# A change to a kernel

A Trainium2 kernel in Tile. Each change is traced through the code before it is run; then its result is given, and at the end why.

## The inputs

From the reference program:

~~~python
D_MODEL = 1024
BATCH = 1
SEQ = 2048
DEPTH = 1
PLE_DIM = 256
MLA_HEADS = 4
QK_NOPE_DIM = 128
QK_ROPE_DIM = 64
QK_HEAD_DIM = QK_NOPE_DIM + QK_ROPE_DIM
V_HEAD_DIM = 128
Q_LORA_RANK = 256
KV_LORA_RANK = 128
ROPE_THETA = 10000.0
MLA_WIDTH = MLA_HEADS * V_HEAD_DIM
Q_BLOCK = 128
MLSTM_HEADS = 4
MLSTM_HEAD_DIM = 128
MLSTM_WIDTH = MLSTM_HEADS * MLSTM_HEAD_DIM
CONV_WIDTH = 4
CHUNK = 64
D_MIX = MLA_WIDTH + MLSTM_WIDTH
IN_SIZES = (Q_LORA_RANK, KV_LORA_RANK, QK_ROPE_DIM, MLSTM_WIDTH, MLSTM_WIDTH, MLSTM_WIDTH, MLSTM_WIDTH, MLSTM_HEADS, MLSTM_HEADS)
D_IN = sum(IN_SIZES)
D_FF = ((8 * D_MODEL + 3 * 256 - 1) // (3 * 256)) * 256
EPS = 1e-6
kernel_name = "hymba_mla_mlstm_layer"
_drawn_inputs = setup_inputs
def setup_inputs(seed: int = 0) -> dict:
    key = jax.random.key(seed)
    ks = jax.random.split(key, 26)
    f32 = jnp.float32
    def nrm(k, shape, scale):
        return jax.random.normal(k, shape, f32) * scale
    def gain(k, shape):
        return 1.0 + 0.05 * jax.random.normal(k, shape, f32)
    L = DEPTH
    x = nrm(ks[0], (BATCH, SEQ, D_MODEL), 1.0)
    p = nrm(ks[1], (DEPTH, BATCH, SEQ, PLE_DIM), 1.0)
    offset = jax.random.randint(ks[2], (BATCH, 1), 0, 1024, dtype=jnp.int32)
    positions = (offset + jnp.arange(SEQ, dtype=jnp.int32)[None, :]).astype(jnp.int32)
    return {
        "x": x,
        "p": p,
        "positions": positions,
        "attn_pre_norm": gain(ks[3], (L, D_MODEL)),
        "attn_post_norm": gain(ks[4], (L, D_MODEL)),
        "w_in": nrm(ks[5], (L, D_MODEL, D_IN), D_MODEL ** -0.5),
        "q_norm": gain(ks[6], (L, Q_LORA_RANK)),
        "kv_norm": gain(ks[7], (L, KV_LORA_RANK)),
        "w_uq": nrm(ks[8], (L, Q_LORA_RANK, MLA_HEADS * QK_HEAD_DIM), Q_LORA_RANK ** -0.5),
        "w_ukv": nrm(ks[9], (L, KV_LORA_RANK, MLA_HEADS * (QK_NOPE_DIM + V_HEAD_DIM)), KV_LORA_RANK ** -0.5),
        "conv_w": nrm(ks[10], (L, CONV_WIDTH, 2 * MLSTM_WIDTH), CONV_WIDTH ** -0.5),
        "conv_b": nrm(ks[11], (L, 2 * MLSTM_WIDTH), 0.02),
        "gate_bias_i": nrm(ks[12], (L, MLSTM_HEADS), 0.1),
        "gate_bias_f": 3.0 + nrm(ks[13], (L, MLSTM_HEADS), 0.5),
        "mlstm_norm": gain(ks[14], (L, MLSTM_WIDTH)),
        "w_out": nrm(ks[15], (L, D_MIX, D_MODEL), D_MIX ** -0.5),
        "ffn_pre_norm": gain(ks[16], (L, D_MODEL)),
        "ffn_post_norm": gain(ks[17], (L, D_MODEL)),
        "w_gate": nrm(ks[18], (L, D_MODEL, D_FF), D_MODEL ** -0.5),
        "w_up": nrm(ks[19], (L, D_MODEL, D_FF), D_MODEL ** -0.5),
        "w_down": nrm(ks[20], (L, D_FF, D_MODEL), D_FF ** -0.5),
        "w_ple_proj": nrm(ks[21], (L, PLE_DIM, D_MODEL), PLE_DIM ** -0.5),
        "w_ple_gate": nrm(ks[22], (L, D_MODEL, D_MODEL), D_MODEL ** -0.5),
    }
def setup_inputs(seed=0):
    import zlib
    import numpy as np
    out = dict(_drawn_inputs(seed))
    spreads = {}
    factors = {'q_norm': 7.204,
     'kv_norm': 4.168,
     'conv_b': 28.607,
     'gate_bias_i': 200.0,
     'gate_bias_f': 30.832,
     'mlstm_norm': 8.0}
    for name, (base, spread) in spreads.items():
        noise = np.random.default_rng([zlib.crc32(name.encode()), seed]).standard_normal(out[name].shape)
        drawn = base * np.exp(spread * noise) if base else spread * noise
        out[name] = __import__('jax').numpy.asarray(drawn.astype(out[name].dtype))
    for name, factor in factors.items():
        out[name] = (out[name] * factor).astype(out[name].dtype)
    return out
~~~

## The kernel

This version passes the check below. Parts that the changes do not touch are left out, as marked.

~~~python
import math
from contextlib import ExitStack
import concourse.bass as bass
import concourse.tile as tile
from concourse import mybir
F32 = mybir.dt.float32
F32R = mybir.dt.float32r
I32 = mybir.dt.int32
AF = mybir.ActivationFunctionType
ALU = mybir.AluOpType
AX = mybir.AxisListType
PSUM = bass.MemoryType.PSUM
DRAM = bass.MemoryType.DRAM
P = 128
D = 1024
T = 2048
TB = 512
NB = T // TB
KD = D // P
DFF = 2816
KF = DFF // P
PLE = 256
H = 4
EPS = 1e-6
QK_SCALE = 192.0 ** -0.5
DH_SCALE = 128.0 ** -0.5
NEG = -1e30
MAGIC_RSQRT = float(0x5F3759DF)
MAGIC_ROUND = 12582912.0
def two_pi_parts():
    import numpy as np
    from fractions import Fraction
    pi = Fraction("3.14159265358979323846264338327950288419716939937510582097494459")
    rest, parts = 2 * pi, []
    for _ in range(6):
        e = math.floor(math.log2(float(rest)))
        step = Fraction(2) ** (e - 10)
        part = (rest // step) * step
        parts.append(float(part))
        rest -= part
    return parts
class Layer:
    def __init__(self, ctx, tc, a):
        self.ctx, self.tc, self.nc, self.a = ctx, tc, tc.nc, a
        self.later = []
    def pool(self, stack, name, bufs=1, space=None):
        kw = {} if space is None else {"space": space}
        return stack.enter_context(self.tc.tile_pool(name=name, bufs=bufs, **kw))
    def setup(self):
# ... lines 50 to 52 left out
        def const(name, shape):
            t = c.tile(shape, F32, name=name)
            nc.scalar.dma_start(out=t, in_=a[name])
            return t
# ... lines 57 to 60 left out
        self.ones = c.tile([P, P], F32, name="ones")
        nc.vector.memset(self.ones, 1.0)
        R = H * T // P
        self.cols = c.tile([P, 3, R], F32, name="g_cols")
        self.dec = c.tile([P, R], F32, name="g_dec")
        self.rmean = {}
        for n in (1024, 256, 128):
            self.rmean[n] = c.tile([P, 1], F32, name=f"rmean{n}")
            nc.vector.memset(self.rmean[n], 1.0 / n)
        dt = self.dram.tile
        self.lat_raw = [dt([3, P, TB], F32, name=f"lat_raw{b}") for b in range(NB)]
        self.lat = [dt([3, P, TB], F32, name=f"lat{b}") for b in range(NB)]
        self.kg = dt([72, T], F32, name="kg")
        self.qk = [dt([8, P, 2 * TB], F32, name=f"qk{i}") for i in range(2)]
        self.vT = [dt([H, P, 2 * TB], F32, name=f"vT{i}") for i in range(2)]
        self.so = [dt([H, P, 2 * TB], F32, name=f"so{i}") for i in range(2)]
        self.q_n = [dt([H, P, TB], F32, name=f"q_n{b}") for b in range(NB)]
        self.k_n = [dt([H, P, TB], F32, name=f"k_n{b}") for b in range(NB)]
        self.v_n = [dt([4, P, H * P], F32, name=f"v_n{b}") for b in range(NB)]
        self.q_r = [dt([2, P, TB], F32, name=f"q_r{b}") for b in range(NB)]
        self.k_r = [dt([64, TB], F32, name=f"k_r{b}") for b in range(NB)]
        self.mix = [dt([2 * H, P, TB], F32, name=f"mix{b}") for b in range(NB)]
        self.y1 = [dt([KD, P, TB], F32, name=f"y1_{b}") for b in range(NB)]
        self.h1 = [dt([KD, P, TB], F32, name=f"h1_{b}") for b in range(NB)]
        self.hf = [dt([KF, P, TB], F32, name=f"hf{b}") for b in range(NB)]
        self.y2 = [dt([KD, P, TB], F32, name=f"y2_{b}") for b in range(NB)]
        self.pj = [dt([KD, P, TB], F32, name=f"pj{b}") for b in range(NB)]
        self.f = [dt([KD, P, TB], F32, name=f"f{b}") for b in range(NB)]
        self.u = [dt([KD, P, TB], F32, name=f"u{b}") for b in range(2)]
        self.h2 = [dt([KD, P, TB], F32, name=f"h2_{b}") for b in range(NB)]
    def tt(self, eng, out, x, y, op):
        (self.nc.gpsimd if eng == "pool" else self.nc.vector).tensor_tensor(out=out, in0=x, in1=y, op=op)
    def split(self, src, hi, lo, hi_eng="act", lo_eng="dve"):
        if hi_eng == "act":
            self.nc.scalar.copy(out=hi, in_=src)
        else:
            self.nc.vector.tensor_copy(out=hi, in_=src)
        self.tt(lo_eng, lo, src, hi.bitcast(F32), ALU.subtract)
    def mm3(self, out, w, x, start, stop):
        mm = self.nc.tensor.matmul
        mm(out, w[0], x[0], start=start, stop=False)
        mm(out, w[0], x[1], start=False, stop=False)
        mm(out, w[1], x[0], start=False, stop=stop)
    def rsqrt(self, pool, name, m, shape):
        v = self.nc.vector
        y = pool.tile(shape, F32, name=name + "_y", bufs=2)
        b = pool.tile(shape, F32, name=name + "_b", bufs=2)
        v.tensor_scalar(y.bitcast(I32), m.bitcast(I32), -0.5, MAGIC_RSQRT, ALU.mult, ALU.add)
        for _ in range(3):
            v.tensor_tensor(b, y, y, ALU.mult)
            v.scalar_tensor_tensor(b, b, -0.5, m, ALU.mult, ALU.mult)
            v.scalar_tensor_tensor(y, b, 1.5, y, ALU.add, ALU.mult)
        return y
    def rms_begin(self, pool, acc, n, name="nrm"):
        nc = self.nc
        st = self.aux()
        for j in range(4):
            nc.tensor.matmul(st[:, j:j + 1], acc[:, j * P:(j + 1) * P], self.rmean[n], start=True, stop=True)
        m = pool.tile([P, 4], F32, name=name + "_m", bufs=2)
        nc.vector.tensor_scalar(m, st[:, 0:4], EPS, None, ALU.add)
        return self.rsqrt(pool, name, m, [P, 4])
    def rms_end(self, pool, y):
        nc = self.nc
        rb = self.aux()
        for j in range(4):
            dg = pool.tile([P, P], F32, name="nrm_dg", bufs=1)
            nc.vector.tensor_scalar(dg, self.ident, y[:, j:j + 1], None, ALU.mult)
            nc.tensor.matmul(rb[:, j * P:(j + 1) * P], self.ones, dg, start=True, stop=True)
        r = pool.tile([P, TB], F32, name="nrm_r", bufs=2)
        nc.scalar.copy(out=r, in_=rb)
        return r
    def rms_later(self, acc, n, then):
        def begin():
            y = self.rms_begin(self.g, acc, n)
            self.later.append(lambda: then(self.rms_end(self.g, y)))
        self.later.append(begin)
    def run_later(self):
        todo, self.later = self.later, []
        for f in todo:
            f()
    def bank(self):
        return self.ps.tile([P, TB], F32, name="ps")
    def aux(self):
        return self.psx.tile([P, TB], F32, name="psx")
    def square_sum(self, acc, src, first, eng="pool"):
        nc, g = self.nc, self.g
        if first:
            nc.scalar.activation(out=acc, in_=src, func=AF.Square)
            return
        sq = g.tile([P, TB], F32, name="sq", bufs=self.sq_bufs)
        nc.scalar.activation(out=sq, in_=src, func=AF.Square)
        self.tt(eng, acc, acc, sq, ALU.add)
    def acc_tile(self):
        return self.g.tile([P, TB], F32, name="acc", bufs=self.acc_bufs)
    def load(self, src):
        t = self.g.tile([P, TB], F32, name="ld", bufs=self.ld_bufs)
        self.nc.sync.dma_start(out=t, in_=src)
        return t
    def x_pair(self, src, lo_eng="dve"):
        g = self.g
        hi = g.tile([P, TB], F32R, name="xh", bufs=28)
        lo = g.tile([P, TB], F32R, name="xl", bufs=28)
        self.split(src, hi, lo, "act", lo_eng)
        return hi, lo
    def w_pair(self, src, n=TB, lo_eng="dve"):
        g = self.g
        hi = g.tile([P, TB], F32R, name="wh", bufs=self.w_bufs)
        lo = g.tile([P, TB], F32R, name="wl", bufs=self.w_bufs)
        self.split(src[:, :n], hi[:, :n], lo[:, :n], "act", lo_eng)
        return hi, lo
    def w_load(self, src, n=TB):
        t = self.g.tile([P, TB], F32, name="wr", bufs=self.wr_bufs)
        self.nc.sync.dma_start(out=t[:, :n], in_=src)
        return t
    def x_ops(self, get):
        g, tt = self.g, self.tt
        ops = [[] for _ in range(7)]
        for kk in range(4):
            b11, b12 = get(kk, 0), get(kk, 1)
            b21, b22 = get(4 + kk, 0), get(4 + kk, 1)
            t1 = g.tile([P, TB], F32, name="tt", bufs=2)
            t2 = g.tile([P, TB], F32, name="tt", bufs=2)
            ops[0].append(self.x_pair(b11, "pool"))
            tt("dve", t1, b12, b11, ALU.subtract)
            tt("dve", t2, b22, t1, ALU.subtract)
            ops[1].append(self.x_pair(t2, "pool"))
            ops[2].append(self.x_pair(b21, "pool"))
            tt("dve", b12, b22, b12, ALU.subtract)
            ops[3].append(self.x_pair(b12, "dve"))
            ops[4].append(self.x_pair(t1, "pool"))
            tt("dve", b21, t2, b21, ALU.subtract)
            ops[5].append(self.x_pair(b21, "dve"))
            ops[6].append(self.x_pair(b22, "pool"))
        return ops
    def w_ops(self, w1, w2):
        g, tt = self.g, self.tt
        a11, a12 = self.w_load(w1[:, 0:512]), self.w_load(w1[:, 512:1024])
        a21, a22 = self.w_load(w2[:, 0:512]), self.w_load(w2[:, 512:1024])
        def tmp():
            return g.tile([P, TB], F32, name="st", bufs=2)
        s1, s2 = tmp(), tmp()
        tt("pool", s1, a21, a22, ALU.add)
        o0 = self.w_pair(a11, lo_eng="pool")
        tt("dve", s2, s1, a11, ALU.subtract)
        o1 = self.w_pair(s2)
        o2 = self.w_pair(a12, lo_eng="pool")
        tt("pool", a21, a11, a21, ALU.subtract)
        o3 = self.w_pair(a21)
        o4 = self.w_pair(s1)
        o5 = self.w_pair(a22, lo_eng="pool")
        tt("dve", a12, a12, s2, ALU.subtract)
        o6 = self.w_pair(a12)
        return [o0, o1, o2, o3, o4, o5, o6]
    def strassen(self, xo, pairs, emit):
        nc, g, tt = self.nc, self.g, self.tt
        def ct():
            return g.tile([P, TB], F32, name="ct", bufs=self.ct_bufs)
        def prod(ps, w, x, kk, start, stop):
            s = slice(kk * P, (kk + 1) * P)
            self.mm3(ps, (w[0][:, s], w[1][:, s]), x[kk], start, stop)
        n = len(pairs)
        for j, (w1, w2) in enumerate(pairs):
            wo = self.w_ops(w1, w2)
            ps = [self.bank() for _ in range(7)]
            if j in (0, n - 1):
                for kk in range(4):
                    for i in range(7):
                        prod(ps[i], wo[i], xo[i], kk, kk == 0, kk == 3)
            else:
                for i in range(7):
                    for kk in range(4):
                        prod(ps[i], wo[i], xo[i], kk, kk == 0, kk == 3)
            self.run_later()
            p1, p6, p2, p7, p5, p4, p3 = ps
            c1, u2, c2, u3, c5, c22 = (ct() for _ in range(6))
            nc.scalar.copy(out=c1, in_=p1)
            tt("dve", u2, p6, c1, ALU.add)
            nc.scalar.copy(out=c2, in_=p2)
            tt("pool", c1, c2, c1, ALU.add)
            emit(j, 0, 0, c1)
            tt("dve", u3, p7, u2, ALU.add)
            nc.scalar.copy(out=c5, in_=p5)
            tt("dve", c22, p5, u3, ALU.add)
            emit(j, 1, 1, c22)
            tt("dve", u3, u3, p4, ALU.subtract)
            emit(j, 1, 0, u3)
            tt("pool", u2, c5, u2, ALU.add)
            tt("dve", u2, p3, u2, ALU.add)
            emit(j, 0, 1, u2)
    def phase1(self):
        nc, a, V = self.nc, self.a, self.vecs
        st = ExitStack()
        with st:
            g = self.g = self.pool(st, "inp")
            self.ps = self.pool(st, "ps", bufs=7, space=PSUM)
            self.psx = self.pool(st, "psx", bufs=1, space=PSUM)
            self.ld_bufs, self.w_bufs, self.ct_bufs = 5, 7, 8
            self.wr_bufs, self.acc_bufs, self.sq_bufs = 5, 2, 1
            halo = None
            rs, xo = {}, {}
            def x_src(k, b):
                return a["xT"][k, :, b * TB:(b + 1) * TB]
            def stats(t, get):
                acc = self.acc_tile()
                for k in range(KD):
                    self.square_sum(acc, get(k, t), k == 0, "pool" if k % 2 else "dve")
                return acc
            def next_u(t, r):
                for k in range(KD):
                    x = self.load(x_src(k, 2 + t))
                    nc.vector.scalar_tensor_tensor(x, x, V[:, k:k + 1], r, ALU.mult, ALU.mult)
                    nc.sync.dma_start(out=self.u[t][k], in_=x)
            def next_stats(t):
                acc = stats(t, lambda k, t: self.load(x_src(k, 2 + t)))
                self.rms_later(acc, 1024, lambda r: next_u(t, r))
            def ops(get):
                def unit(k, t):
                    x = get(k, t)
                    nc.vector.scalar_tensor_tensor(x, x, V[:, k:k + 1], rs[t], ALU.mult, ALU.mult)
                    return x
                return self.x_ops(unit)
            pw = [self.w_pair(self.w_load(a["w_ple_proj"][:, i * 512:(i + 1) * 512])) for i in range(4)]
            self.embed_proj(0, pw)
            first = {}
            def keep(k, t):
                if (k, t) not in first:
                    if k == 7:
                        x = g.tile([P, TB], F32, name="ld", bufs=self.ld_bufs)
                    else:
                        x = g.tile([P, TB], F32, name="xh" if k % 4 < 2 else "xl", bufs=28)
                    nc.sync.dma_start(out=x, in_=x_src(k, t))
                    first[k, t] = x
                return first[k, t]
            for k in (0, 4, 1, 5, 2, 6, 3, 7):
                for t in range(2):
                    keep(k, t)
            for t in range(2):
                rs[t] = self.rms_end(g, self.rms_begin(g, stats(t, keep), 1024))
            for b in range(1, NB):
                self.embed_proj(b, pw)
            xo = ops(keep)
            halo = self.project(0, xo, None, next_stats)
            self.rope_tables()
            self.up_proj(0)
            xo = self.x_ops(lambda k, t: self.load(self.u[t][k]))
            self.project(1, xo, halo, None)
            self.up_proj(1)
    def up_proj(self, tb):
        nc, a, g = self.nc, self.a, self.g
        lat = [[self.x_pair(self.load(self.lat[2 * tb + t][i]), "pool") for i in range(3)] for t in range(2)]
        def put(ps, dst):
            c = g.tile([P, TB], F32, name="ct", bufs=self.ct_bufs)
            nc.scalar.copy(out=c, in_=ps)
            nc.sync.dma_start(out=dst, in_=c)
        def weight(name, c0):
            return self.w_pair(self.w_load(a[name][:, c0:c0 + 512]), lo_eng="pool")
        wk, wv = weight("w_ukv", 0), weight("w_ukv", 512)
        for t in range(2):
            b = 2 * tb + t
            ckv = lat[t][2]
            for h in range(H):
                ps = self.bank()
                s = slice(h * P, (h + 1) * P)
                self.mm3(ps, (wk[0][:, s], wk[1][:, s]), ckv, True, True)
                put(ps, self.k_n[b][h])
            for j in range(4):
                ps = self.bank()
                s = slice(j * P, (j + 1) * P)
                self.mm3(ps, (ckv[0][:, s], ckv[1][:, s]), wv, True, True)
                put(ps, self.v_n[b][j])
        for i0 in (2, 0, 1):
            w = weight("w_uq", i0 * 512)
            for t in range(2):
                b = 2 * tb + t
                cq = lat[t]
                rot = []
                for i in range(2):
                    ps = self.bank()
                    for k in range(2):
                        s = slice((2 * i + k) * P, (2 * i + k + 1) * P)
                        self.mm3(ps, (w[0][:, s], w[1][:, s]), cq[k], k == 0, k == 1)
                    if i0 < 2:
                        put(ps, self.q_n[b][2 * i0 + i])
                    else:
                        rot.append(ps)
                if i0 == 2:
                    cs, sn = self.angles(b)
                    for z, (x, y, op) in enumerate(((0, 1, ALU.subtract), (1, 0, ALU.add))):
                        t1 = g.tile([P, TB], F32, name="ct", bufs=self.ct_bufs)
                        t2 = g.tile([P, TB], F32, name="ct", bufs=self.ct_bufs)
                        nc.vector.tensor_tensor(t1, rot[x], cs, ALU.mult)
                        nc.vector.tensor_tensor(t2, rot[y], sn, ALU.mult)
                        nc.gpsimd.tensor_tensor(t1, t1, t2, op)
                        nc.sync.dma_start(out=self.q_r[b][z], in_=t1)
                    self.rope_key(b, cs, sn)
    def angles(self, b):
        out = []
        for z in range(2):
            t = self.g.tile([P, TB], F32, name="ld", bufs=self.ld_bufs)
            for j in range(4):
                self.nc.sync.dma_start(out=t[32 * j:32 * j + 32, :], in_=self.cs[z, 32 * b:32 * b + 32, :])
            out.append(t)
        return out
    def rope_key(self, b, cs, sn):
        nc = self.nc
        tok = slice(b * TB, (b + 1) * TB)
        kc, ks = (self.g.tile([P, TB], F32, name="ld", bufs=self.ld_bufs) for _ in range(2))
        nc.sync.dma_start(out=kc[0:64], in_=self.kg[0:64, tok])
        nc.sync.dma_start(out=ks[0:32], in_=self.kg[32:64, tok])
        nc.sync.dma_start(out=ks[32:64], in_=self.kg[0:32, tok])
        nc.vector.tensor_tensor(kc[0:64], kc[0:64], cs[0:64], ALU.mult)
        nc.gpsimd.tensor_tensor(ks[0:64], ks[0:64], sn[0:64], ALU.mult)
        nc.vector.tensor_tensor(kc[0:32], kc[0:32], ks[0:32], ALU.subtract)
        nc.vector.tensor_tensor(kc[32:64], kc[32:64], ks[32:64], ALU.add)
        nc.sync.dma_start(out=self.k_r[b], in_=kc[0:64])
    def embed_proj(self, b, pw):
        nc, a, g = self.nc, self.a, self.g
        pp = []
        for k in range(2):
            x = g.tile([P, TB], F32, name="tt", bufs=2)
            nc.sync.dma_start(out=x, in_=a["pT"][k, :, b * TB:(b + 1) * TB])
            pp.append(self.x_pair(x, "pool"))
        for n in range(KD):
            ps = self.bank()
            for k in range(2):
                s = slice((2 * (n % 2) + k) * P, (2 * (n % 2) + k + 1) * P)
                self.mm3(ps, (pw[n // 2][0][:, s], pw[n // 2][1][:, s]), pp[k], k == 0, k == 1)
            c = g.tile([P, TB], F32, name="ct", bufs=self.ct_bufs)
            nc.scalar.copy(out=c, in_=ps)
            nc.sync.dma_start(out=self.pj[b][n], in_=c)
    def project(self, tb, xo, halo, between):
        nc, a, g, V = self.nc, self.a, self.g, self.vecs
        T2 = 2 * TB
        new_halo = g.tile([P, 8, 3], F32, name="halo", bufs=2)
        raws, acc_q, acc_kv = {}, {}, {}
        order = [(2, 3), (0, 1)] + [(4 + 2 * i, 5 + 2 * i) for i in range(8)]
        def normalise(b, idx, r, g0):
            for j, i in enumerate(idx):
                x = self.load(self.lat_raw[b][i])
                nc.vector.scalar_tensor_tensor(x, x, V[:, g0 + j:g0 + j + 1], r, ALU.mult, ALU.mult)
                nc.sync.dma_start(out=self.lat[b][i], in_=x)
        def emit(j, n, t, c):
            i = order[j][n]
            b = 2 * tb + t
            if tb == 1 and (j, n, t) == (3, 0, 0):
                self.gates()
            if between is not None and j in (5, 6) and (n, t) == (0, 0):
                between(j - 5)
            if i == 3:
                nc.sync.dma_start(out=self.kg[:, b * TB:(b + 1) * TB], in_=c[:72])
            elif i < 3:
                nc.sync.dma_start(out=self.lat_raw[b][i], in_=c)
                accs, last = (acc_kv, True) if i == 2 else (acc_q, t in acc_q)
                if t not in accs:
                    accs[t] = self.acc_tile()
                    self.square_sum(accs[t], c, True)
                else:
                    self.square_sum(accs[t], c, False)
                if last:
                    if i == 2:
                        self.rms_later(accs[t], 128, lambda r: normalise(b, (2,), r, 10))
                    else:
                        self.rms_later(accs[t], 256, lambda r: normalise(b, (0, 1), r, 8))
            elif i < 12:
                i -= 4
                if i not in raws:
                    raws[i] = [g.tile([P, T2 + 3], F32, name="raw", bufs=2), 0]
                    raw = raws[i][0]
                    if tb == 0:
                        nc.gpsimd.memset(raw[:, 0:3], 0.0)
                    else:
                        nc.gpsimd.tensor_copy(out=raw[:, 0:3], in_=halo[:, i, :])
                raw = raws[i][0]
                nc.scalar.copy(out=raw[:, 3 + t * TB:3 + (t + 1) * TB], in_=c)
                raws[i][1] += 1
                if raws[i][1] == 2:
                    nc.gpsimd.tensor_copy(out=new_halo[:, i, :], in_=raw[:, T2:T2 + 3])
                    cw = self.convp[:, 5 * i:5 * i + 5]
                    for o in (0, TB):
                        cv = g.tile([P, TB], F32, name="cv", bufs=1)
                        nc.scalar.activation(out=cv, in_=raw[:, o:o + TB], func=AF.Identity,
                                             scale=cw[:, 0:1], bias=cw[:, 4:5])
                        for k in range(1, 4):
                            nc.vector.scalar_tensor_tensor(cv, raw[:, o + k:o + k + TB], cw[:, k:k + 1], cv,
                                                           ALU.mult, ALU.add)
                        nc.scalar.activation(out=cv, in_=cv, func=AF.Silu)
                        nc.sync.dma_start(out=self.qk[tb][i, :, o:o + TB], in_=cv)
            elif i < 16:
                nc.sync.dma_start(out=self.vT[tb][i - 12, :, t * TB:(t + 1) * TB], in_=c)
            else:
                h = i - 16
                nc.scalar.activation(out=c, in_=c, func=AF.Sigmoid)
                nc.gpsimd.tensor_tensor(c, c, V[:, 11 + h:12 + h].broadcast_to([P, TB]), ALU.mult)
                nc.sync.dma_start(out=self.so[tb][h, :, t * TB:(t + 1) * TB], in_=c)
        w = a["w_in"]
        self.strassen(xo, [(w[p], w[q]) for p, q in order], emit)
        return new_halo
    def rope_tables(self):
        nc, a, g = self.nc, self.a, self.g
        v, stt, ts, tt = nc.vector, nc.vector.scalar_tensor_tensor, nc.vector.tensor_scalar, nc.vector.tensor_tensor
        c2 = two_pi_parts()
        def tl(name, dt=F32):
            return g.tile([P, TB], dt, name="xh", bufs=28)
        pos = tl("pos", I32)
        for b in range(NB):
            nc.scalar.dma_start(out=pos[32 * b:32 * b + 32, :],
                                in_=a["positions"][b * TB:(b + 1) * TB].partition_broadcast(32))
        r = tl("r")
        ropec = g.tile([P, 1], F32, name="ropec")
        nc.scalar.dma_start(out=ropec, in_=a["ropec"])
        v.tensor_copy(out=r, in_=pos)
        ts(r, r, ropec[:, 0:1], None, ALU.mult)
        k, kh, kl = tl("k"), tl("kh", F32R), tl("kl")
        for parts in (c2, c2[:4]):
            ts(k, r, 1.0 / (2.0 * math.pi), MAGIC_ROUND, ALU.mult, ALU.add)
            ts(k, k, MAGIC_ROUND, None, ALU.subtract)
            v.tensor_copy(out=kh, in_=k)
            tt(kl, k, kh.bitcast(F32), ALU.subtract)
            for c in parts:
                stt(r, kh.bitcast(F32), -c, r, ALU.mult, ALU.add)
                stt(r, kl, -c, r, ALU.mult, ALU.add)
        h, z, s, co = tl("h"), tl("z"), tl("s"), tl("c")
        ts(h, r, 0.5, None, ALU.mult)
        tt(z, h, h, ALU.mult)
        f = math.factorial
        ts(s, z, 1.0 / f(13), None, ALU.mult)
        for d, sg in ((11, -1), (9, 1), (7, -1), (5, 1), (3, -1)):
            stt(s, s, sg / f(d), z, ALU.add, ALU.mult)
        stt(s, s, 1.0, h, ALU.add, ALU.mult)
        ts(co, z, 1.0 / f(12), None, ALU.mult)
        for d, sg in ((10, -1), (8, 1), (6, -1), (4, 1), (2, -1)):
            stt(co, co, sg / f(d), z, ALU.add, ALU.mult)
        ts(co, co, 1.0, None, ALU.add)
        sin, cos = k, kl
        stt(sin, s, 2.0, co, ALU.mult, ALU.mult)
        stt(cos, s, -2.0, s, ALU.mult, ALU.mult)
        ts(cos, cos, 1.0, None, ALU.add)
        self.cs = self.dram.tile([2, P, TB], F32, name="cs")
        nc.scalar.dma_start(out=self.cs[0], in_=cos)
        nc.scalar.dma_start(out=self.cs[1], in_=sin)
    def phase2(self):
        nc, a = self.nc, self.a
        st = ExitStack()
        with st:
# ... lines 505 to 509 left out
            self.Cst = mp.tile([P, H, 130], F32, name="Cst", bufs=2)
            nc.vector.memset(self.Cst, 0.0)
            self.mask2 = mp.tile([P, P], F32, name="mask2")
            nc.sync.dma_start(out=self.mask2, in_=a["mask_sl"])
            self.vaug = []
            for i in range(3):
                t = mp.tile([P, H, 130], F32, name=f"vaug{i}")
# ... lines 517 to 519 left out
    def gates(self):
        nc, a, gp = self.nc, self.a, self.g
        v, act = nc.vector, nc.scalar.activation
        NC = T // P
        R = H * NC
        def g(name, shape=(R, P)):
            return gp.tile(list(shape), F32, name="g_" + name, bufs=1)
        rows = []
        for _ in range(2):
            x = gp.tile([P, 4, P], F32, name="ct", bufs=self.ct_bufs)
# ... lines 530 to 532 left out
        self.rd = self.dram.tile([2, R, P], F32, name="g_rd")
# ... lines 534 to 548 left out
        ag = self.dram.tile([2, R], F32, name="g_ag")
# ... lines 550 to 561 left out
        md = self.dram.tile([3, R], F32, name="g_md")
# ... lines 563 to 582 left out
    def mlstm(self, gi):
        nc, mp = self.nc, self.mp
        v, mm = nc.vector, nc.tensor.matmul
        NC = T // P
        half, o2 = divmod(gi * 256, 2 * TB)
        b, off = divmod(gi * 256, TB)
        def bank():
            return self.psM.tile([P, TB], F32, name="ps_m")
        qk = mp.tile([P, 8, 256], F32, name="qk", bufs=2)
        nc.sync.dma_start(out=qk, in_=self.qk[half].rearrange("i p t -> p i t")[:, :, o2:o2 + 256])
        so = mp.tile([P, H, 256], F32, name="so", bufs=1)
        nc.sync.dma_start(out=so, in_=self.so[half].rearrange("h p t -> p h t")[:, :, o2:o2 + 256])
        vt = mp.tile([P, H, 256], F32, name="vt", bufs=1)
        nc.sync.dma_start(out=vt, in_=self.vT[half].rearrange("h p t -> p h t")[:, :, o2:o2 + 256])
        hb = mp.tile([P, 2, H, P], F32, name="hb", bufs=1)
        ss = mp.tile([P, 8], F32, name="ss", bufs=2)
        for cc in range(2):
# ... lines 600 to 607 left out
            mxb = mp.tile([P, H, P], F32, name="mxb", bufs=2)
            inb = mp.tile([P, H, P], F32, name="inb", bufs=2)
# ... lines 610 to 623 left out
            kw = mp.tile([P, H, P], F32, name="kw", bufs=1)
            v.tensor_tensor(kw, k_ps.rearrange("p (h l) -> p h l", l=P), cols[1].broadcast_to([P, H, P]), ALU.mult)
            Cn = mp.tile([P, H, 130], F32, name="Cst", bufs=2)
            dn = mp.tile([P, H], F32, name="dn", bufs=2)
# ... lines 628 to 648 left out
            for h in range(H):
                sq = mp.tile([P, P], F32, name="hsq", bufs=2)
                nc.scalar.activation(out=sq, in_=hb[:, cc, h], func=AF.Square, accum_out=ss[:, 4 * cc + h:4 * cc + h + 1])
            self.Cst = Cn
        m = mp.tile([P, 8], F32, name="hm", bufs=2)
# ... lines 654 to 657 left out
        o = mp.tile([P, H, 256], F32, name="mo", bufs=1)
# ... lines 659 to 665 left out
    def attention(self, st):
        nc, a = self.nc, self.a
        ap = self.ap = self.pool(st, "attn")
        self.identr = ap.tile([P, P], F32R, name="identr")
        nc.vector.tensor_copy(out=self.identr, in_=self.ident)
        mraw = ap.tile([P, 384], F32, name="mraw")
        nc.sync.dma_start(out=mraw, in_=a["mask_qk"])
        self.mask = ap.tile([P, 384], F32R, name="mask")
        nc.vector.tensor_copy(out=self.mask, in_=mraw)
        self.pz = []
        for s in range(2):
            t = ap.tile([P, 2, 256], F32R, name=f"pz{s}")
# ... lines 678 to 680 left out
        for h in range(H):
            self.kn, self.vn = [], []
            for qb in range(NB):
                self.kn.append(self.fetch(self.k_n[qb][h], "kn", 6))
                self.vn.append(self.fetch(self.v_n[qb][:, :, h * P:(h + 1) * P].rearrange("t p d -> p t d"), "vn", 6))
                if h == 0:
                    raw = ap.tile([P, TB], F32, name="araw", bufs=3)
                    for z in range(2):
                        nc.sync.dma_start(out=raw[64 * z:64 * z + 64], in_=self.k_r[qb])
                    hi, lo = (ap.tile([P, TB], F32R, name=f"kr{s}_{qb}") for s in range(2))
# ... lines 691 to 695 left out
    def fetch(self, src, name, bufs):
        ap = self.ap
        raw = ap.tile([P, TB], F32, name="araw", bufs=3)
        if len(src.shape) == 3:
            self.nc.sync.dma_start(out=raw.rearrange("p (t d) -> p t d", d=P), in_=src)
        else:
            self.nc.sync.dma_start(out=raw, in_=src)
        hi = ap.tile([P, TB], F32R, name=name + "h", bufs=bufs)
        lo = ap.tile([P, TB], F32R, name=name + "l", bufs=bufs)
        self.split(raw, hi, lo, "act", "pool")
        return hi, lo
    def attend(self, h, qb):
# ... lines 708 to 711 left out
        raw = ap.tile([P, TB], F32, name="araw", bufs=3)
        for z in range(4):
            nc.sync.dma_start(out=raw[32 * z:32 * z + 32], in_=self.q_r[qb][z % 2, 32 * h:32 * h + 32])
        qr = ap.tile([P, TB], F32R, name="qr", bufs=2)
        nc.scalar.copy(out=qr, in_=raw)
        nc.gpsimd.tensor_tensor(qr[64:128], raw[64:128], qr[64:128].bitcast(F32), ALU.subtract)
        nch = qb + 1
        mx = ap.tile([P, 4, nch], F32, name=f"mx{nch}", bufs=2)
        sm = ap.tile([P, 4, nch], F32, name=f"sm{nch}", bufs=2)
        pt = {}
        for j in range(4):
            qs = slice(j * P, (j + 1) * P)
            for c in range(nch):
# ... lines 725 to 727 left out
                s_ps = self.psS.tile([P, TB], F32, name="ps_s")
# ... lines 729 to 732 left out
                mm(o, qr[:, qs], kr[c][0][:, :n], start=False, stop=False)
                mm(o, qr[:, qs], kr[c][1][:, :n], start=False, stop=not diag)
                if diag:
                    if j == 0:
                        mm(s_ps[:, 0:256], self.identr, self.mask[:, 128:384], start=False, stop=True)
                    else:
                        mm(s_ps[:, (j - 1) * P:(j + 1) * P], self.identr, self.mask[:, 0:256], start=False, stop=True)
                v.tensor_reduce(mx[:, j, c:c + 1], s_ps[:, :w], axis=AX.X, op=ALU.max, negate=True)
                p = pt[j, c] = ap.tile([P, TB], F32, name="p", bufs=22)
                nc.scalar.activation(out=p[:, :w], in_=s_ps[:, :w], func=AF.Exp,
                                     bias=mx[:, j, c:c + 1], accum_out=sm[:, j, c:c + 1])
        fac = ap.tile([P, 4, nch], F32, name=f"fac{nch}", bufs=2)
        if nch == 1:
            v.reciprocal(fac, sm)
        else:
            rs = ap.tile([P, 4], F32, name="rs", bufs=2)
            mn = ap.tile([P, 4], F32, name="mn", bufs=2)
# ... lines 750 to 756 left out
        for c in range(nch):
            for j in range(4):
                w = (j + 1) * P if c == qb else TB
                sl = pt[j, c][:, :w]
                if (j + 2 * c) % 5 < 2:
                    v.tensor_scalar(sl, sl, fac[:, j, c:c + 1], None, ALU.mult)
                else:
                    nc.gpsimd.tensor_tensor(sl, sl, fac[:, j, c:c + 1].broadcast_to([P, w]), ALU.mult)
        o_ps = self.psO.tile([P, TB], F32, name="ps_o")
        nkt = 4 * qb + 4
        for kt in range(nkt):
            j0 = max(0, kt - 4 * qb)
            t_ps = self.psT.tile([P, TB], F32, name="ps_t")
            kc = slice((kt % 4) * P, (kt % 4 + 1) * P)
            for j in range(j0, 4):
                nc.tensor.transpose(t_ps[:, j * P:(j + 1) * P], pt[j, kt // 4][:, kc], self.ident)
# ... lines 773 to 776 left out
            else:
                th = ap.tile([P, TB], F32R, name="pth", bufs=3)
                tl = ap.tile([P, TB], F32R, name="ptl", bufs=3)
                ph, pl = th[:, c0:], tl[:, c0:]
                a0, b0 = c0, 0
            nc.scalar.copy(out=ph[:, b0:], in_=t_ps[:, c0:])
            v.tensor_tensor(pl[:, b0:], t_ps[:, c0:], ph[:, b0:].bitcast(F32), ALU.subtract)
            vk = (vn[kt // 4][0][:, kc], vn[kt // 4][1][:, kc])
            self.mm3(o_ps[:, a0:], vk, (ph, pl), kt == 0, kt == nkt - 1)
        o = ap.tile([P, TB], F32, name="ao", bufs=2)
        nc.scalar.copy(out=o, in_=o_ps)
        nc.sync.dma_start(out=self.mix[qb][h], in_=o)
    def phase3(self):
        nc, a, V = self.nc, self.a, self.vecs
        st = ExitStack()
        with st:
            g = self.g = self.pool(st, "ffn")
            self.ps = self.pool(st, "ps", bufs=7, space=PSUM)
            self.psx = self.pool(st, "psx", bufs=1, space=PSUM)
            self.ld_bufs, self.w_bufs, self.ct_bufs = 5, 7, 8
            self.wr_bufs, self.acc_bufs, self.sq_bufs = 5, 4, 1
            rf, f_done = {}, []
            self.h2_done = 0
            def linear(xo, w, nt, tb, dst, accs, copy_eng="act"):
                for t in range(2):
                    accs[2 * tb + t] = self.acc_tile()
                seen = set()
                def emit(j, n, t, c):
                    b = 2 * tb + t
                    nc.sync.dma_start(out=dst[b][2 * j + n], in_=c)
                    self.square_sum(accs[b], c, b not in seen)
                    seen.add(b)
                self.strassen(xo, [(w[2 * j], w[2 * j + 1]) for j in range(nt // 2)], emit)
            acc1 = {}
            def first_norm(b, r):
                acc = self.acc_tile()
                for n in range(KD):
                    y = self.load(self.y1[b][n])
                    x = self.load(a["xT"][n, :, b * TB:(b + 1) * TB])
                    nc.vector.scalar_tensor_tensor(y, y, V[:, 16 + n:17 + n], r, ALU.mult, ALU.mult)
                    nc.vector.tensor_tensor(y, y, x, ALU.add)
                    nc.sync.dma_start(out=self.h1[b][n], in_=y)
                    self.square_sum(acc, y, n == 0)
                if b < 2:
                    self.later.append(lambda: rf.__setitem__(b, self.rms_begin(g, acc, 1024, f"rf{b}")))
                else:
                    self.rms_later(acc, 1024, lambda r: make_f(b, r))
            def make_f(b, r):
                for n in range(KD):
                    x = self.load(self.h1[b][n])
                    nc.vector.scalar_tensor_tensor(x, x, V[:, 24 + n:25 + n], r, ALU.mult, ALU.mult)
                    nc.sync.dma_start(out=self.f[b][n], in_=x)
                f_done.append(b)
            for tb in range(2):
                xo = self.x_ops(lambda k, t: self.load(self.mix[2 * tb + t][k]))
                linear(xo, a["w_out"], KD, tb, self.y1, acc1)
                for b in (2 * tb, 2 * tb + 1):
                    self.rms_later(acc1[b], 1024, lambda r, b=b: first_norm(b, r))
            for tb in range(2):
                def get(k, t):
                    b = 2 * tb + t
                    x = self.load(self.h1[b][k])
                    nc.vector.scalar_tensor_tensor(x, x, V[:, 24 + k:25 + k], r[t], ALU.mult, ALU.mult)
                    return x
                if tb == 0:
                    while 1 not in rf:
                        self.run_later()
                    r = [self.rms_end(g, rf[t]) for t in range(2)]
                    self.gate_up(0, self.x_ops(get))
                else:
                    while 3 not in f_done:
                        self.run_later()
                    self.gate_up(1, self.x_ops(lambda k, t: self.load(self.f[2 + t][k])))
            for b in range(NB):
                xs = [self.x_pair(self.load(self.hf[b][k]), "pool" if k % 3 == 0 else "dve") for k in range(KF)]
                acc = self.acc_tile()
                for n in range(KD):
                    ps = self.bank()
                    for k0 in range(0, KF, 4):
                        kn = min(4, KF - k0)
                        w = self.w_load(a["w_down"][n][:, k0 * P:(k0 + kn) * P], kn * P)
                        w = self.w_pair(w, kn * P, "pool" if k0 % 8 else "dve")
                        for k in range(kn):
                            s = slice(k * P, (k + 1) * P)
                            self.mm3(ps, (w[0][:, s], w[1][:, s]), xs[k0 + k], k0 + k == 0, k0 + k == KF - 1)
                    if n in (2, 4):
                        self.run_later()
                    y = g.tile([P, TB], F32, name="ct", bufs=self.ct_bufs)
                    nc.vector.tensor_copy(out=y, in_=ps)
                    nc.sync.dma_start(out=self.y2[b][n], in_=y)
                    self.square_sum(acc, y, n == 0)
                self.rms_later(acc, 1024, lambda r, b=b: self.second_norm(b, r))
            for tb in range(2):
                while self.h2_done < 2 * tb + 2:
                    self.run_later()
                self.embed(tb, self.x_ops(lambda k, t: self.load(self.h2[2 * tb + t][k])))
    def second_norm(self, b, r):
        nc, V = self.nc, self.vecs
        for n in range(KD):
            y, h = self.load(self.y2[b][n]), self.load(self.h1[b][n])
            nc.vector.scalar_tensor_tensor(y, y, V[:, 32 + n:33 + n], r, ALU.mult, ALU.mult)
            nc.gpsimd.tensor_tensor(y, y, h, ALU.add)
            nc.sync.dma_start(out=self.h2[b][n], in_=y)
        self.h2_done = b + 1
    def gate_up(self, tb, xo):
        nc, a, g = self.nc, self.a, self.g
        sil, up = {}, {}
        def emit(j, n, t, c):
            if n == 0:
                nc.scalar.activation(out=c, in_=c, func=AF.Silu)
                sil[t] = c
            else:
                up[t] = c
            if t in sil and t in up:
                s = sil.pop(t)
                self.tt("pool" if t else "dve", s, up.pop(t), s, ALU.mult)
                nc.sync.dma_start(out=self.hf[2 * tb + t][j], in_=s)
        self.strassen(xo, [(a["w_gate"][j], a["w_up"][j]) for j in range(KF)], emit)
    def embed(self, tb, xo):
        nc, a, g = self.nc, self.a, self.g
        def emit(j, n, t, c):
            i = 2 * j + n
            b = 2 * tb + t
            nc.scalar.activation(out=c, in_=c, func=AF.Sigmoid)
            p, x = self.load(self.pj[b][i]), self.load(self.h2[b][i])
            nc.vector.tensor_tensor(p, p, c, ALU.mult)
            nc.gpsimd.tensor_tensor(p, p, x, ALU.add)
            nc.sync.dma_start(out=a["outT"][i, :, b * TB:(b + 1) * TB], in_=p)
        w = a["w_ple_gate"]
        self.strassen(xo, [(w[2 * j], w[2 * j + 1]) for j in range(KD // 2)], emit)
def layer(tc, a, phases=3):
    with ExitStack() as ctx:
        k = Layer(ctx, tc, a)
        k.setup()
        for i in range(1, phases + 1):
            getattr(k, f"phase{i}")()
        return k
def layout(inp):
    import numpy as np
    n = {k: np.asarray(v) for k, v in inp.items()}
    f = lambda x: np.ascontiguousarray(x)
    c128 = lambda v: v.reshape(-1, P).T
    def tiles(w):
        K, N = w.shape
        return w.reshape(K // P, P, N // P, P).transpose(2, 1, 0, 3).reshape(N // P, P, K)
    a = {}
    a["xT"] = f(n["x"][0].T.reshape(KD, P, T))
    a["pT"] = f(n["p"][0, 0].T.reshape(2, P, T))
    a["positions"] = f(n["positions"][0].astype(np.int32))
    w = n["w_in"][0]
# ... lines 927 to 941 left out
    a["w_ple_gate"] = f(tiles(n["w_ple_gate"][0]))
    a["w_ple_proj"] = f(tiles(n["w_ple_proj"][0]).transpose(1, 0, 2).reshape(P, 2048))
    vecs = np.zeros((P, 48), np.float32)
    for o, nm in ((0, "attn_pre_norm"), (8, "q_norm"), (10, "kv_norm"), (11, "mlstm_norm"),
# ... lines 946 to 953 left out
    a["ropec"] = f(np.tile(inv, 4)[:, None])
# ... lines 955 to 960 left out
def kernel(**inputs):
# ... lines 962 to 967 left out
    for name, v in arrays.items():
        aps[name] = nc.dram_tensor(name, v.shape, mybir.dt.from_np(v.dtype), kind="ExternalInput").ap()
    aps["outT"] = nc.dram_tensor("outT", (KD, P, T), F32, kind="ExternalOutput").ap()
# ... lines 971 to 976 left out
~~~

## The check

Each version is built for the chip and then run in the instruction-level simulator with its race detector on. The run must end, and the outputs must be finite and agree with the reference within bounds. A version can fail by a data race, a semaphore race, a deadlock, NaN or inf, wrong values, a read of memory that it has not written, or a refusal by the build. The simulator fills memory that was never written with NaN and refuses most reads of bytes that still belong to an earlier tile. Tile gives a tile its slot at its first write; tiles of one tag take their slots in the order in which the code first writes them, while other ready work may be reordered; a deadlock over slots is found when the kernel is built.

## Change 1, to the kernel above

~~~diff
--- before.py
+++ after.py
@@ -84,7 +84,6 @@
         self.h1 = [dt([KD, P, TB], F32, name=f"h1_{b}") for b in range(NB)]
         self.hf = [dt([KF, P, TB], F32, name=f"hf{b}") for b in range(NB)]
         self.y2 = [dt([KD, P, TB], F32, name=f"y2_{b}") for b in range(NB)]
-        self.pj = [dt([KD, P, TB], F32, name=f"pj{b}") for b in range(NB)]
         self.f = [dt([KD, P, TB], F32, name=f"f{b}") for b in range(NB)]
         self.u = [dt([KD, P, TB], F32, name=f"u{b}") for b in range(2)]
         self.h2 = [dt([KD, P, TB], F32, name=f"h2_{b}") for b in range(NB)]
@@ -226,10 +225,14 @@
                 for kk in range(4):
                     for i in range(7):
                         prod(ps[i], wo[i], xo[i], kk, kk == 0, kk == 3)
+                    if kk == 1:
+                        self.run_later()
             else:
                 for i in range(7):
                     for kk in range(4):
                         prod(ps[i], wo[i], xo[i], kk, kk == 0, kk == 3)
+                    if i == 3:
+                        self.run_later()
             self.run_later()
             p1, p6, p2, p7, p5, p4, p3 = ps
             c1, u2, c2, u3, c5, c22 = (ct() for _ in range(6))
@@ -279,8 +282,7 @@
                     nc.vector.scalar_tensor_tensor(x, x, V[:, k:k + 1], rs[t], ALU.mult, ALU.mult)
                     return x
                 return self.x_ops(unit)
-            pw = [self.w_pair(self.w_load(a["w_ple_proj"][:, i * 512:(i + 1) * 512])) for i in range(4)]
-            self.embed_proj(0, pw)
+            self.rope_tables()
             first = {}
             def keep(k, t):
                 if (k, t) not in first:
@@ -296,11 +298,8 @@
                     keep(k, t)
             for t in range(2):
                 rs[t] = self.rms_end(g, self.rms_begin(g, stats(t, keep), 1024))
-            for b in range(1, NB):
-                self.embed_proj(b, pw)
             xo = ops(keep)
             halo = self.project(0, xo, None, next_stats)
-            self.rope_tables()
             self.up_proj(0)
             xo = self.x_ops(lambda k, t: self.load(self.u[t][k]))
             self.project(1, xo, halo, None)
@@ -373,21 +372,6 @@
         nc.vector.tensor_tensor(kc[0:32], kc[0:32], ks[0:32], ALU.subtract)
         nc.vector.tensor_tensor(kc[32:64], kc[32:64], ks[32:64], ALU.add)
         nc.sync.dma_start(out=self.k_r[b], in_=kc[0:64])
-    def embed_proj(self, b, pw):
-        nc, a, g = self.nc, self.a, self.g
-        pp = []
-        for k in range(2):
-            x = g.tile([P, TB], F32, name="tt", bufs=2)
-            nc.sync.dma_start(out=x, in_=a["pT"][k, :, b * TB:(b + 1) * TB])
-            pp.append(self.x_pair(x, "pool"))
-        for n in range(KD):
-            ps = self.bank()
-            for k in range(2):
-                s = slice((2 * (n % 2) + k) * P, (2 * (n % 2) + k + 1) * P)
-                self.mm3(ps, (pw[n // 2][0][:, s], pw[n // 2][1][:, s]), pp[k], k == 0, k == 1)
-            c = g.tile([P, TB], F32, name="ct", bufs=self.ct_bufs)
-            nc.scalar.copy(out=c, in_=ps)
-            nc.sync.dma_start(out=self.pj[b][n], in_=c)
     def project(self, tb, xo, halo, between):
         nc, a, g, V = self.nc, self.a, self.g, self.vecs
         T2 = 2 * TB
@@ -793,7 +777,7 @@
             g = self.g = self.pool(st, "ffn")
             self.ps = self.pool(st, "ps", bufs=7, space=PSUM)
             self.psx = self.pool(st, "psx", bufs=1, space=PSUM)
-            self.ld_bufs, self.w_bufs, self.ct_bufs = 5, 7, 8
+            self.ld_bufs, self.w_bufs, self.ct_bufs = 6, 7, 7
             self.wr_bufs, self.acc_bufs, self.sq_bufs = 5, 4, 1
             rf, f_done = {}, []
             self.h2_done = 0
@@ -894,14 +878,35 @@
         self.strassen(xo, [(a["w_gate"][j], a["w_up"][j]) for j in range(KF)], emit)
     def embed(self, tb, xo):
         nc, a, g = self.nc, self.a, self.g
+        pp = []
+        for t in range(2):
+            for k in range(2):
+                x = self.load(a["pT"][k, :, (2 * tb + t) * TB:(2 * tb + t + 1) * TB])
+                hi = g.tile([P, TB], F32R, name="acc", bufs=self.acc_bufs)
+                lo = g.tile([P, TB], F32R, name="nrm_r" if t == 0 else "ppl", bufs=2)
+                self.split(x, hi, lo, "act", "pool")
+                pp.append((hi, lo))
+        wp = {}
         def emit(j, n, t, c):
             i = 2 * j + n
             b = 2 * tb + t
+            if j not in wp:
+                wp.clear()
+                wp[j] = self.w_pair(self.w_load(a["w_ple_proj"][:, j * 512:(j + 1) * 512]))
+            w = wp[j]
+            ps = self.aux()
+            for k in range(2):
+                s = slice((2 * n + k) * P, (2 * n + k + 1) * P)
+                self.mm3(ps, (w[0][:, s], w[1][:, s]), pp[2 * t + k], k == 0, k == 1)
             nc.scalar.activation(out=c, in_=c, func=AF.Sigmoid)
-            p, x = self.load(self.pj[b][i]), self.load(self.h2[b][i])
-            nc.vector.tensor_tensor(p, p, c, ALU.mult)
-            nc.gpsimd.tensor_tensor(p, p, x, ALU.add)
-            nc.sync.dma_start(out=a["outT"][i, :, b * TB:(b + 1) * TB], in_=p)
+            nc.vector.tensor_tensor(c, ps, c, ALU.mult)
+            if i < 4 and t == 1:
+                nc.vector.tensor_tensor(c, c, self.load(self.h2[b][i]), ALU.add)
+            else:
+                hi, lo = xo[0][i] if i < 4 else xo[6 if t else 2][i - 4]
+                nc.vector.tensor_tensor(c, c, hi.bitcast(F32), ALU.add)
+                nc.gpsimd.tensor_tensor(c, c, lo.bitcast(F32), ALU.add)
+            nc.sync.dma_start(out=a["outT"][i, :, b * TB:(b + 1) * TB], in_=c)
         w = a["w_ple_gate"]
         self.strassen(xo, [(w[2 * j], w[2 * j + 1]) for j in range(KD // 2)], emit)
 def layer(tc, a, phases=3):
~~~

### Trace

1. The hunks in order.
 - `setup`: the DRAM tiles `pj` go away.
 - `strassen`: `run_later()` is added after `kk == 1` (edge pairs) or `i == 3` (inner pairs). It touches tags `psx`, `nrm_*`, `rf*`, `ld`, `sq` and `acc`.
 - `phase1`: `pw` and the `embed_proj` calls go, and `rope_tables()` moves to the front (tag `xh`, DRAM `cs`).
 - `embed_proj` is deleted.
 - `phase3`: `ld_bufs` 5 to 6, `ct_bufs` 8 to 7.
 - `embed`: `pp` puts four hi tiles in `acc` (4 slots), the lo tiles of t=0 in `nrm_r` (2 slots) and those of t=1 in `ppl` (2 slots). Each emit runs a product into `self.aux()` (`psx`, 1 slot). The residual now comes from `xo`.

2. Does anything still read `pj` or call `embed_proj`? The only reader was `p, x = self.load(self.pj[b][i]), ...`, now replaced. Nothing printed is left over.

3. `rope_tables()` first: it reads `a["positions"]`, `a["ropec"]` and its own tiles. It writes `self.cs`, read only by `angles` in `up_proj`, which is later. Its nine `xh` tiles die inside it, and `keep` then takes 8 of the 28 slots. No live name is touched.

4. `run_later` earlier in phase 1. `next_stats(0)` is called in the emit of j=5, and its begin is queued. At j=6, after i=3, begin runs: `st = self.aux()`, four matmuls, and a read on VectorE. The trailing call then runs end. One `psx` tile is live at a time, and `r` takes one of two free `nrm_r` slots. The lat entries, queued at j=0 and j=1, are finished by j=2, before `up_proj(0)`. The matmuls inserted among the products of the seven `ps` banks write another bank, so `has_written` in those seven is untouched.

5. `run_later` earlier in phase 3, `linear` for tb=1. At j=0 after kk=1 the begins of b=0 and b=1 read `acc1[0]` and `acc1[1]`. The trailing call runs both ends and `first_norm`, taking two `acc` slots. The tb=1 accumulators are first written in the emits afterwards and take the other two. That is 4 of 4, with nothing owed to later code.

6. Space in phase 3, in bytes per partition.
 - 2048-byte tiles: `xh`, `xl` 56; `wh`, `wl` 14; `wr` 5; `tt` 2; `st` 2; `ct` 7; `ld` 6; `acc` 4; `sq` 1; `nrm_r` 2; `ppl` 2. That is 101 tiles, 206848.
 - `nrm_dg` 512, about 18 small slots at 32 bytes 576, and the printed constants about 2500. The total is near 210400 against about 212800 (about 208 KiB).
 - Part of `setup` is left out, so the last two KiB or so cannot be closed here. No overrun follows from the printed lines.

7. What is pending in `later` when `embed(0)` starts? Each down-projection block b ends with `self.rms_later(acc, 1024, ...)`, queuing a begin.
 - Block 1: n=2 runs begin 0, n=4 runs end 0 and `second_norm(0)`.
 - Block 3: n=2 runs begin 2, n=4 runs end 2, so `h2_done` is 3. At its end begin 3 is queued.
 - For tb=0, `while self.h2_done < 2 * tb + 2` tests 3 < 2 and runs nothing. `embed(0)` is entered with begin 3 pending.

8. Can the four hi tiles get `acc` slots? Block 3's `acc` is unread, so it holds one of four. `pp[0]` to `pp[2]` fit, while `pp[3]`'s hi waits for begin 3. Begin 3 sits after kk=1 of j=0. The products before it read `wo` and `xo`, not `pp`, and Tile may schedule other ready work ahead of the waiting copy. Begin 3 writes `psx` before any emit does. This wait alone can be met.

9. Can end 3 get its `nrm_r` slot? `pp[0]` and `pp[1]` wrote `name="nrm_r" if t == 0`, taking both slots in code order. The earlier `r` of block 2 had finished in `second_norm(2)`, so they get them. The lo tiles are read by `mm(out, w[0], x[1], ...)` in every t=0 emit; the last is `emit(3, 1, 0, u3)`. Both slots are therefore held until j=3.

10. j=0 of `embed(0)` by hand. After kk=1: begin 3, end 3 queued. After kk=3: the trailing `self.run_later()` runs end 3:
 - `rb = self.aux()` takes the only `psx` slot, written by four matmuls.
 - `r = pool.tile(... name="nrm_r", bufs=2)`, then `nc.scalar.copy(out=r, in_=rb)`, is the only read of `rb`, and its first write of `r` needs an `nrm_r` slot.
 - Next, `emit(0, 0, 0, c1)` calls `ps = self.aux()`, which needs the `psx` slot `rb` holds.

11. Following the ring: the copy to `r` waits for `pp[0].lo` or `pp[1].lo` to be released. Their release waits for the t=0 products of every emit, up to j=3. Each of those products writes a `psx` tile, the first after `rb` in code order. That tile waits for `rb`'s release, which waits for the copy to `r`. Could reordering escape? Tiles of one tag are first written in code order, so the emit's `ps` cannot go before `rb`, nor `r` before the pp lo tiles. Neither tag has a third holder that could leave. The ring is closed on every schedule.

12. Does the new mid-loop call avoid it? It only moves begin 3 earlier; end 3 still comes after `pp` was written and before the first emit. In `embed(1)` nothing would be pending.

13. Remaining places in `embed`. `wp[j]` is the eighth `wh`/`wl` pair, and it takes a slot whose products are issued; o6 of j+1 then waits for emits already issued. The residual indices match: `xo[0]` is b11, `xo[2]` is b21 split before `b21` is overwritten, `xo[6]` is b22. VectorE reads PSUM once in `tensor_tensor(c, ps, c)`, and GpSimd reads SBUF only. These are legal.

14. Weighing: phases 1 and 2 show no fault in the printed lines, and space has a small unseen remainder. The ring between the two `nrm_r` slots and the single `psx` slot is certain, and a slot deadlock is found at build, before any value is computed. The forecast is a deadlock in `embed(0)`.

Verdict before the run: it deadlocks (chance of passing: 4 in 100).

### Result

The version deadlocked.

~~~text
DeadlockException: Deadlock detected!
Tile psx_25124 (needed by I-25125, InstMatmult from kernel.py::100) is waiting for a slot of tag 'psx' (without tag= or offset=, a tile's tag is its name) of pool 'psx' (bufs=1); all of that tag's slots are held by psx_25037.
Tile nrm_r_25050 (needed by I-25051, InstTensorCopy from kernel.py::129) is waiting for a slot of tag 'nrm_r' (without tag= or offset=, a tile's tag is its name) of pool 'ffn' (bufs=2); all of that tag's slots are held by nrm_r_24864, nrm_r_24870.
Tile ld_25073 (needed by I-25074, InstDMACopy from kernel.py::156) is waiting for a slot of tag 'ld' (without tag= or offset=, a tile's tag is its name) of pool 'ffn' (bufs=6); all of that tag's slots are held by ld_25052, ld_25054, ld_25059, ld_25061, ld_25066, ld_25068.
Tile ct_25317 (needed by I-25342, InstTensorCopy from kernel.py::245) is waiting for a slot of tag 'ct' (without tag= or offset=, a tile's tag is its name) of pool 'ffn' (bufs=7); all of that tag's slots are held by ct_25108, ct_25109, ct_25111, ct_25113, ct_25313, ct_25314, ct_25316.
Tile ps_25431 (needed by I-25482, InstMatmult from kernel.py::100) is waiting for a slot of tag 'ps' (without tag= or offset=, a tile's tag is its name) of pool 'ps' (bufs=7); all of that tag's slots are held by ps_25226, ps_25227, ps_25228, ps_25427, ps_25428, ps_25429, ps_25430.
Tile wh_25604 (needed by I-25606, InstTensorCopy from kernel.py::94) is waiting for a slot of tag 'wh' (without tag= or offset=, a tile's tag is its name) of pool 'ffn' (bufs=7); all of that tag's slots are held by wh_25120, wh_25325, wh_25414, wh_25418, wh_25423, wh_25530, wh_25599.
Tile wr_25985 (needed by I-25986, InstDMACopy from kernel.py::172) is waiting for a slot of tag 'wr' (without tag= or offset=, a tile's tag is its name) of pool 'ffn' (bufs=5); all of that tag's slots are held by wr_25590, wr_25592, wr_25594, wr_25731, wr_25983.
[cut]
~~~

## Trying a fix

Step 11's ring: psx_25124 is the first emit product, psx_25037 is end 3's rb, nrm_r_25050 is its r, and nrm_r_24864 and nrm_r_24870 are the t=0 lo tiles of pp. Block 3's norm must finish before pp is written, so the loop should drain to NB.

~~~diff
--- before.py
+++ after.py
@@ -852,5 +852,5 @@
                 self.rms_later(acc, 1024, lambda r, b=b: self.second_norm(b, r))
             for tb in range(2):
-                while self.h2_done < 2 * tb + 2:
+                while self.h2_done < NB:
                     self.run_later()
                 self.embed(tb, self.x_ops(lambda k, t: self.load(self.h2[2 * tb + t][k])))
~~~

At tb=0 the count is 3, so two calls run begin 3, end 3 and second_norm(3). Then later is empty, no acc or nrm_r tile is live, and pp gets four acc and two nrm_r slots. Emits use psx one at a time, and each wp pair follows its seven products. What remains is phase 3 space, near 210400 of about 212800 bytes with part of setup unseen, and the values of the new embed, whose indices match. Chance of passing: 88 in 100.

The patched version passed the check.

The run confirms that draining block 3's norm before `pp` is written opens the ring, and that phase 3 fits in space; it was not run on a chip. The patch cures the fault. It puts the whole of block 3's norm before `embed(0)` in code order, where the change had left it inside the first pair; Tile may still reorder ready work around it. "Block 3's norm must finish before pp is written" is too strong: a separate tag for the t=0 lo tiles would also let `r` have its slot, but its two slots take 4096 bytes, more than step 6's total leaves, so something else would have to shrink.

## Why change 1 failed

The rule, given under "The check", is that tiles of one tag get slots in the code order of their first writes, so the first emit's `ps` cannot pass `rb`, nor `r` the lo tiles. Before the change `nrm_r` held only the short-lived `r` of a norm, and the emits of `embed` took no `psx` tile, so a norm left pending there could always finish.

On a chip. The build stops while the instructions are being ordered, so no program exists and nothing reaches a chip.

The trace in hindsight. Steps 9 to 11 hold and decided the case: both `nrm_r` slots held to j=3, `rb` in the single `psx` slot, and `ps` behind it in code order. Step 7's count of what is pending is borne out too. Step 12 is wrong that the new call "only moves begin 3 earlier": without it the trailing call of j=0 would run begin 3, and end 3 would come in the trailing call of j=1, after the emits of j=0. The ring would then close on the emits of j=1, since the t=0 lo tiles are held to j=3. Step 1 is too broad on the residual: for i < 4 and t = 1 it is still loaded from `h2`.

The failing version's message reports slots, not space. The patched version keeps every tag and count of step 6, so its pass closes the space remainder that left-out lines of `setup` had kept open. It also keeps the extra `wh`/`wl` pair of step 13 and the earlier `run_later()` calls of steps 4 and 5, so those doubts close in the simulator. Step 8's wait of `pp[3]` for begin 3 no longer arises there, so the pass does not test it.

To carry over. When a long-lived tile borrows the tag of a helper, list the deferred callbacks still queued at that point and check whether any needs a slot of that tag while holding another slot that the long-lived tile's own readers need.
